# A change to a kernel

A Trainium2 kernel in raw Bass. Each change is traced through the code before it is run; then its result is given, and at the end why.

## The inputs

From the reference program:

~~~python
D_MODEL = 1024
BATCH = 1
SEQ = 512
DEPTH = 2
DEC_BATCH = 8
DEC_SEQ = 1
PAST_LEN = 1024
PAGE_SIZE = 128
HEAD_DIM = 64
H_RET = 8
H_SB = 8
RET_WIDTH = H_RET * HEAD_DIM
SB_WIDTH = H_SB * HEAD_DIM
IN0_WIDTH = 4 * RET_WIDTH + 4 * SB_WIDTH
RET_CHUNK = 128
ROPE_BASE = 10000.0
Q_BLOCK = 128
H_NSA = 16
G_NSA = 2
HPG = H_NSA // G_NSA
NSA_WIDTH = H_NSA * HEAD_DIM
KV_WIDTH = G_NSA * HEAD_DIM
IN1_SIZES = (NSA_WIDTH, KV_WIDTH, KV_WIDTH, KV_WIDTH, KV_WIDTH, KV_WIDTH, KV_WIDTH, NSA_WIDTH, 3 * H_NSA)
IN1_WIDTH = NSA_WIDTH * 2 + KV_WIDTH * 6 + 3 * H_NSA
CMP_BLOCK = 32
SEL_BLOCK = 64
TOP_N = 16
WINDOW = 512
FORCE_BONUS = 1000.0
NEG_INF = -1e30
EPS = 1e-6
kernel_name = 'hybrid_retention_stickbreak_nsa_step'
~~~

The reference program's inputs, by name, type and shape:

~~~text
x_prompt: float32 [1, 512, 1024]
x_sample: float32 [8, 1, 1024]
state_ret: float32 [8, 8, 64, 64]
cache_sb_k: float32 [80, 128, 8, 64]
cache_sb_v: float32 [80, 128, 8, 64]
cache_cmp_k: float32 [80, 128, 2, 64]
cache_cmp_v: float32 [80, 128, 2, 64]
cache_sel_k: float32 [80, 128, 2, 64]
cache_sel_v: float32 [80, 128, 2, 64]
cache_win_k: float32 [8, 512, 2, 64]
cache_win_v: float32 [8, 512, 2, 64]
page_table: int32 [8, 8]
norm0_g: float32 [1024]
w_in0: float32 [1024, 4096]
ret_gn_g: float32 [8, 64]
sb_qn_g: float32 [64]
sb_kn_g: float32 [64]
w_out0: float32 [1024, 1024]
norm1_g: float32 [1024]
w_in1: float32 [1024, 2864]
nsa_qn_g: float32 [64]
cmp_kn_g: float32 [64]
sel_kn_g: float32 [64]
win_kn_g: float32 [64]
cmp_pe: float32 [32, 64]
w_cmp_k: float32 [32, 64, 64]
w_cmp_v: float32 [32, 64, 64]
w_out1: float32 [1024, 1024]
~~~

## The kernel

This version passes the check below. Parts that the changes do not touch are left out, as marked.

~~~python
import math
from contextlib import ExitStack, contextmanager
import numpy as np
import concourse.bass as bass
from concourse import mybir
F32 = mybir.dt.float32
I32 = mybir.dt.int32
ALU = mybir.AluOpType
ACT = mybir.ActivationFunctionType
AX = mybir.AxisListType
P = 128
D = 1024
KT = D // P
SEQ = 512
NT = SEQ // P
NB = 8
PAST = 1024
PAGE = 128
NPG = PAST // PAGE
DH = 64
H = 8
HW = H * DH
NHP = H // 2
CH = 512
W0 = 8 * HW
W1 = 2864
HN = 16
G = 2
HPG = HN // G
CB = 32
NCB = PAST // CB
NPB = SEQ // CB
NSB = PAST // 64
EPS = 1e-6
NEG = -1e30
SCALE = DH ** -0.5
SQ, SK, SV, SG, RQ, RK, RV, RG = range(8)
SECTION = [(i + 4) % 8 for i in range(8)]
AUX = [("ident", P), ("tri_neg", P), ("ones_neg", P), ("strict", P), ("strict_neg", P),
# ... lines 40 to 46 left out
AT = {}
# ... lines 48 to 51 left out
NAUX = _n
# ... lines 53 to 55 left out
    def put(name, a):
        a = np.asarray(a, f)
        lo, hi = AT[name]
        c[:a.shape[0], lo:hi] = a.reshape(a.shape[0], -1)
# ... lines 60 to 100 left out
    def __init__(self, eng, sem):
        self.eng, self.sem, self.n, self.base = eng, sem, 0, 0
    def done(self, ins):
        ins.then_inc(self.sem, 1)
        self.n += 1
        self.eng.wait_ge(self.sem, self.base + self.n)
    @contextmanager
    def loop(self, count, steps):
        start = self.n
        with self.eng.Fori(0, count) as i:
            self.base, self.n = i * steps + start, 0
            yield i
            assert self.n == steps, (self.n, steps)
        self.base, self.n = 0, start + count * steps
class Marks:
    def __init__(self, sem, names):
        self.sem, self.names, self.given = sem, names, 0
    def next(self, name):
        assert self.names[self.given] == name, name
        self.given += 1
        return self.sem, 1
    def at(self, name):
        return self.sem, self.names.index(name) + 1
def build(nc, ins, outs):
    with ExitStack() as ctx:
        def sb(name, shape, dt=F32):
            return ctx.enter_context(nc.sbuf_tensor(name, shape, dt))
        def sem(name):
            return ctx.enter_context(nc.semaphore(name))
        def dram(name, shape):
            return nc.dram_tensor(name, shape, F32, kind="Internal").ap()
        ps = ctx.enter_context(nc.psum_tensor("ps", [P, 8, CH], F32))
# ... lines 133 to 136 left out
        NX, NQ, NPAGES = KT * (SEQ + NB), NB * HW, 4 * HW
        arena = sb("arena", [P, NX + NQ + NPAGES])
# ... lines 139 to 146 left out
        def cst(name, rows=P):
            lo, hi = AT[name]
            return aux[0:rows, lo:hi]
        def flat(a):
            return a.rearrange("p a b -> p (a b)")
# ... lines 152 to 159 left out
        act_step, dve_step, pool_step = sem("act_step"), sem("dve_step"), sem("pool_step")
# ... lines 161 to 181 left out
        Q1, KC, VC, KS, VS, KW, VW, GATE, BG = 0, 1024, 1152, 1280, 1408, 1536, 1664, 1792, 2816
        P_OFF, PT_OFF = 2864, 3376
        N_CMP = NB * NCB + NPB
# ... lines 185 to 192 left out
        small = work[:, 2624:2880]
        KZ = 2 * SEQ + NPB
        Kz = arena[:, 0:4 * KZ].rearrange("p (g u c) -> p g u c", g=G, u=2)
        q_tok, qTs = arena[:, 4160:4672], arena[:, 4672:5184]
        p_cmp = arena[:, 5184:5696].rearrange("p (t u n) -> p t u n", t=NT, u=2)
        p_cmpT = arena[:, 5696:6208]
# ... lines 199 to 203 left out
        p_impT = arena[:, 4864:5120].rearrange("p (j c) -> p j c", j=2)
        oT1 = arena[:, 6976:7232].rearrange("p (w c) -> p w c", w=2)
        o3 = arena[:, 7232:7616]
        o_row = arena[0:NB, 7616:8640]
        slot1 = pages[:, 1:4, :]
        wcmp = [wring[:, u].rearrange("p k c -> p (k c)").rearrange("p (l m) -> p l m", l=CB) for u in range(2)]
        d_q, d_kv, d_g, d_o = (dram("d_q", (NB, D)), dram("d_kv", (NB, G, 4, DH)), dram("d_g", (NB, 3 * HN)), dram("d_o", (NB, D)))
# ... lines 211 to 217 left out
            sem(x) for x in ("cv_turned", "cv_ready", "kz_turned", "kz_T", "kz_swapped", "kz_ready"))
        nq_staged, nq_turned, nq_T, nc_s, nc_max, nc_exp, nc_p, nc_turned, nc_T = (
            sem(x) for x in ("nq_staged", "nq_turned", "nq_T", "nc_s", "nc_max", "nc_exp", "nc_p", "nc_turned", "nc_T"))
        n_s, n_max, n_p, n_t, n_av, n_o = (sem("n_" + x) for x in ("s", "max", "p", "t", "av", "o"))
        n_pt = [sem("n_pt_sel"), sem("n_pt_win")]
        r_sent, r_back = sem("r_sent"), sem("r_back")
        marks_dve = Marks(sem("sample_dve"), ["r_dup", "r_kn", "i_zero", "r_pad", "i_max", "i_p", "i_neg", "sk_max", "sv_oT", "sv_sum", "sv_done"])
        marks_pe = Marks(sem("sample_pe"), ["r_spread", "r_turned", "i_s", "i_sum", "i_o", "sk_pturned", "sv_back"])
# ... lines 226 to 230 left out
        def sec(t, s, r=None):
            return z[0:(r or rows[t]), t, s * HW:(s + 1) * HW]
        def quarters(a, e):
            return [(c // P * 32, c, min(c + P, e)) for c in range(a, e, P)]
        def heads(a):
            return a.rearrange("p (h d) -> p h d", d=DH)
        def bc(a, shape):
            return a.broadcast_to(shape)
        def page_group(eng, name, col, dst, sem_):
            src = ins[name].rearrange("n p g d -> n p (g d)")
            for m in range(4):
                page = eng.value_load(table[0:1, bass.ds(col + m, 1)], min_val=0, max_val=src.shape[0] - 1)
                eng.dma_start(dst[:, m * P:(m + 1) * P].rearrange("p (a c) -> p a c", a=1),
                              src[bass.ds(page, 1)].rearrange("n p c -> p n c")).then_inc(sem_, 16)
# ... lines 245 to 259 left out
        def by_pair(a):
            return a.rearrange("p (b a e) -> p b a e", b=NB, a=NHP)
        with nc.Block() as block:
# ... lines 263 to 294 left out
                def store(out, src):
                    sp.dma_start(out, src).then_inc(stored, 16)
                    n_store[0] += 16
# ... lines 298 to 361 left out
            def _(pool):
# ... lines 363 to 366 left out
                def load_pages(cache, before):
                    src = ins[cache].rearrange("n p h d -> n p (h d)")
                    with pool.Fori(0, NB * NPG // 4) as r:
                        for u in range(4):
                            pool.wait_ge(page_free, r * 4 + (before + u + 1))
                            page = pool.value_load(table[0:1, bass.ds(r * 4 + u, 1)], min_val=0, max_val=src.shape[0] - 1)
                            pool.dma_start(pages[:, u:u + 1, :], src[bass.ds(page, 1)].rearrange("n p c -> p n c")
                                           ).then_inc(page_loaded[u], 16)
                load_pages("cache_sb_k", 0)
                with pool.Fori(0, NT) as t:
                    pool.wait_ge(ret_staged, t + 1)
                    nc.gpsimd.tensor_tensor(heads(kd), heads(qk_st[:, HW:2 * HW]),
                                            bc(cst("k_decay").unsqueeze(2), [P, H, DH]), ALU.mult).then_inc(ret_kd, 1)
                    pool.wait_ge(ret_kv, t + 1)
                load_pages("cache_sb_v", NB * NPG)
                pool.wait_ge(mm_done, 5 * (10 + NC1))
                nc.gpsimd.memset(wring[:], 0.0).then_inc(wz, 1)
                pool.wait_ge(wz, 1)
                for v, wname in enumerate(("w_cmp_k", "w_cmp_v")):
                    for g in range(G):
                        pool.dma_start(wcmp[v][g * DH:(g + 1) * DH, :, g * DH:(g + 1) * DH],
                                       ins[wname].rearrange("l d e -> d l e")).then_inc(wcmp_loaded[v], 16)
                for win, loaded, used in (("cache_win_k", sk_loaded, sk_turned), ("cache_win_v", sv_loaded, sv_used)):
                    with pool.Fori(0, NB) as b:
                        pool.wait_ge(used, b * 3 + 3)
                        pool.dma_start(slot1[:, 2].rearrange("p (t c) -> p t c", t=4),
                                       ins[win][bass.ds(b, 1)].rearrange("b (t p) g d -> p (b t) (g d)", p=P)).then_inc(loaded[2], 16)
            kT_s = xflat[:, 1024:1536]
            def q_s(h2):
                return xflat[:, 1536 + h2 * 512:2048 + h2 * 512]
            def sp_s(h2, s):
                off = 2560 + h2 * 1280 + [0, 512, 896, 1152][s]
                return xflat[:, off:off + (NT - s) * P]
            def a_s(h2, s):
                off = RQ * HW + h2 * HW
                return z[:, s, off:off + (NT - s) * P]
            def xk(w):
                return arena[:, 4672 + w * 512:5184 + w * 512]
            win_neg = arena[0:NB * G, 7200:7712]
            tmp3 = work[:, 2048:2560]
            o3b = small[:, 64:192]
            def nmax(u):
                return small[:, 16 + u % 8:17 + u % 8]
            def dens(u):
                t, h2, br = units[u]
                c = 32 + 6 * (t % 2) + 2 + 2 * br + h2
                return small[:, c:c + 1]
            units = [(t, h2, br) for t in range(NT) for h2 in range(2) for br in range(2)]
            blocks = [(h2, s) for h2 in range(2) for s in (3, 2, 1, 0)]
            NBK = len(blocks)
            @block.tensor
            def _(pe):
                ident = cst("ident")
                def turn(source, done_sem, ready_sem, free_sem, before):
                    for t in range(NT + 1):
                        n, r = before + t, rows[t]
                        pe.wait_ge(ready_sem, n + 1) if ready_sem is not None else None
                        if t >= 2:
                            pe.wait_ge(free_sem, n - 1)
                        for k in range(KT):
                            b = 4 + 2 * (t % 2) + k // 4
                            mm = pe.transpose(ps[:, b, (k % 4) * P:(k % 4) * P + r], source(t, k), ident[0:r, 0:r])
                        mm.then_inc(done_sem, 1)
# ... lines 430 to 490 left out
                with pe.Fori(0, NHP) as i:
# ... lines 492 to 497 left out
                    def scores(j):
                        h2, s = blocks[j]
                        pe.wait_ge(sb_sp, i * NBK + (j + 1))
                        pe.matmul(ps[:, 2 + j % 2, 0:(NT - s) * P], kT_s[:, s * P:(s + 1) * P], q_s(h2)[:, s * P:SEQ],
                                  start=True, stop=True).then_inc(sb_z, 1)
                    def values(h2):
                        pe.wait_ge(sb_a, i * NBK + (4 * h2 + 6))
                        pe.wait_ge(sb_mixed, i * 2 + (h2 + 1))
                        for t in range(NT):
                            for s in range(t + 1):
                                mm = pe.matmul(ps[:, 6, (NT * h2 + t) * DH:(NT * h2 + t + 1) * DH], a_s(h2, s)[:, (t - s) * P:(t - s + 1) * P],
                                               z[:, s, bass.ds(i * P + (SV * HW + h2 * DH), DH)], start=(s == 0), stop=(s == t))
                        mm.then_inc(sb_o, 1)
                    def sample_page(j):
                        if j % NPG == 0:
                            pe.wait_ge(ds_stage, i + 1)
                            pe.wait_ge(ds_om, i * 2 + (j // NPG + 1))
                        pe.wait_ge(page_loaded[j % 4], i * 64 + 16 * (NB * NPG // 4 + j // 4 + 1))
                        row = j % 4 * 32
                        pe.matmul(ps[row:row + 32, 7, :], a_st[:, j, :], pages[:, j % 4, :],
                                  start=(j % NPG < 4), stop=(j % NPG >= 4)).then_inc(page_free, 1)
                    scores(0)
                    scores(1)
                    for j, (h2, s) in enumerate(blocks):
                        N = (NT - s) * P
# ... lines 523 to 599 left out
                for w in range(2):
                    pe.matmul(ps[:, 5 + w, :], cst("swap"), xk(w), start=True, stop=True)
                pe.matmul(ps[:, 7, 0:NPB], cst("swap"), ckT[:, NB * NCB:N_CMP], start=True, stop=True).then_inc(kz_swapped, 1)
                pe.wait_ge(kz_ready, 1)
                pe.wait_ge(cv_ready, 1)
                with pe.Fori(0, HN // 2) as i:
                    g = i // 4
                    pe.wait_ge(nq_staged, i + 1)
                    for t in range(NT):
                        mm = pe.transpose(ps[:, 4, t * P:(t + 1) * P], q_tok[:, t * P:(t + 1) * P], ident)
                    mm.then_inc(nq_turned, 1)
                    pe.wait_ge(nq_T, i + 1)
                    for t in range(NT):
                        for h2 in range(2):
                            mm = pe.matmul(ps[:, 5, (2 * t + h2) * NPB:(2 * t + h2 + 1) * NPB], qTs[:, t * P:(t + 1) * P],
                                           Kz[:, bass.ds(g, 1), h2, 2 * SEQ:KZ], start=True, stop=True)
                    mm.then_inc(nc_s, 1)
                    def s1(u):
                        t, h2, br = units[u]
                        N = (t + 1) * P
                        pe.wait_ge(n_p, i * 16 + (u + 1))
                        pe.matmul(ps[:, u % 4, 0:N], qTs[:, t * P:(t + 1) * P], Kz[:, bass.ds(g, 1), h2, br * SEQ:br * SEQ + N],
                                  start=True, stop=True).then_inc(n_s, 1)
                    def turn_p(u):
                        t, h2, br = units[u]
                        pe.wait_ge(n_p, i * 16 + (u + 5))
                        pe.wait_ge(n_pt[br], i * 8 + (u // 2 + 1))
                        for s in range(t + 1):
                            mm = pe.transpose(ps[:, 4 + br, s * P:(s + 1) * P], z[:, u % 4, P_OFF + s * P:P_OFF + (s + 1) * P], ident)
                        mm.then_inc(n_t, 1)
                    def av(u):
                        t, h2, br = units[u]
                        pe.wait_ge(n_pt[br], i * 8 + (u // 2 + 2))
                        if u % 4 == 0:
                            pe.wait_ge(n_o, i * 4 + (t + 1))
                            pe.matmul(ps[:, 6 + t % 2, 0:P], p_cmpT[:, t * P:(t + 1) * P],
                                      cv_pair.rearrange("p (g c) -> p g c", g=G)[:, bass.ds(g, 1), :], start=True, stop=True)
                        for s in range(t + 1):
                            col = (VS, VW)[br]
                            mm = pe.matmul(ps[:, 6 + t % 2, P + br * P + h2 * DH:P + br * P + (h2 + 1) * DH],
                                           z[:, u % 4, PT_OFF + s * P:PT_OFF + (s + 1) * P],
                                           z[:, s, bass.ds(g * DH + col, DH)], start=(s == 0), stop=(s == t))
                        mm.then_inc(n_av, 1)
                    s1(0)
                    s1(1)
                    pe.wait_ge(nc_p, i + 1)
                    for t in range(NT):
                        mm = pe.transpose(ps[:, 4, t * P:(t + 1) * P], p_cmp[:, t].rearrange("p u n -> p (u n)"), ident)
                    mm.then_inc(nc_turned, 1)
                    pe.wait_ge(nc_T, i + 1)
                    for u in range(16):
                        if u + 2 < 16:
                            s1(u + 2)
                        turn_p(u)
                        if u:
                            av(u - 1)
                    av(15)
                pe.wait_ge(r_back, 48)
                pe.matmul(ps[:, 0, 0:4 * DH], cst("spread", NB * G), kn_bg, start=True, stop=True).then_inc(*marks_pe.next("r_spread"))
                pe.wait_ge(*marks_dve.at("r_dup"))
                pe.transpose(ps[:, 1, 0:P], q_dup, ident).then_inc(*marks_pe.next("r_turned"))
                pe.wait_ge(*marks_act.at("r_QT"))
                pe.matmul(ps[:, 2, 0:NB * NCB], QT, ckT[:, 0:NB * NCB], start=True, stop=True).then_inc(*marks_pe.next("i_s"))
                pe.wait_ge(*marks_dve.at("i_p"))
                for j in range(2):
                    pe.transpose(ps[:, 3, j * P:(j + 1) * P], p_imp[:, j * P:(j + 1) * P], ident)
                pe.matmul(ps[0:NB * G, 5, 0:NB * NCB], cst("group_sum"), p_imp, start=True, stop=True).then_inc(*marks_pe.next("i_sum"))
                pe.wait_ge(*marks_act.at("i_T"))
                for j in range(2):
# ... lines 669 to 681 left out
                    def turn_k(q):
                        pe.wait_ge(sk_loaded[q], (b * 64 + 64) if q < 2 else (b * 16 + 16))
                        pe.wait_ge(sk_T, b * 3 + (q + 1))
                        for m in range(4):
                            mm = pe.transpose(ps[:, 4 + q, m * P:(m + 1) * P], slot1[:, q, m * P:(m + 1) * P], ident)
                        mm.then_inc(sk_turned, 1)
# ... lines 688 to 700 left out
                with pe.Fori(0, NB) as b:
                    for q in range(3):
                        pe.wait_ge(sv_loaded[q], (b * 64 + 64) if q < 2 else (b * 16 + 16))
                        for m in range(4):
                            j = 4 * q + m
# ... lines 706 to 709 left out
                for w in range(2):
                    mm = pe.transpose(ps[:, 2, w * P:(w + 1) * P], oT1[:, w], ident)
                mm.then_inc(*marks_pe.next("sv_back"))
                pe.wait_ge(n_o, 2 + 4 * (HN // 2))
                pe.wait_ge(*marks_dve.at("sv_done"))
                turn(lambda t, k: z[0:rows[t], t, GATE + k * P:GATE + (k + 1) * P], mix_turned, None, mix_T, 5)
                pe.wait_ge(mix_T, 10)
# ... lines 717 to 720 left out
            def _(act):
                st = Steps(act, act_step)
                def rsqrt(a, n, sem_, value):
                    st.done(nc.scalar.activation(a, a, ACT.Ln, bias=EPS, scale=1.0 / n))
                    nc.scalar.activation(a, a, ACT.Exp, scale=-0.5).then_inc(sem_, 1)
                    act.wait_ge(sem_, value)
                def norm_x(layer):
                    for t in range(NT + 1):
                        r = rows[t]
                        st.done(nc.scalar.activation(work[0:r, 2 * D:3 * D], xres[0:r, t, :], ACT.Square,
                                                     accum_out=stats[0:r, 80 + t:81 + t]))
                    rsqrt(stats[:, 80:85], D, rstd_x, layer + 1)
                    for t in range(NT + 1):
                        r, n = rows[t], 5 * layer + t
                        if t >= 2:
                            act.wait_ge(xt_summed, n - 1)
                        nc.scalar.activation(work[0:r, (t % 2) * D:(t % 2 + 1) * D], xres[0:r, t, :], ACT.Copy,
                                             scale=stats[0:r, 80 + t:81 + t]).then_inc(xn_ready, 1)
                LOG_EXP = "natural_log_exp_and_others"
# ... lines 740 to 762 left out
                def softplus_tail(src, dst, sem_):
                    st.done(nc.scalar.activation(dst, src, ACT.Abs))
                    st.done(nc.scalar.activation(dst, dst, ACT.Exp, scale=-1.0))
                    nc.scalar.activation(dst, dst, ACT.Ln, bias=1.0).then_inc(sem_, 1)
# ... lines 767 to 803 left out
                    def tail_of(j):
                        h2, s = blocks[j]
                        act.wait_ge(sb_z, i * NBK + (j + 1))
                        act.wait_ge(sb_sp, i * NBK + (j + 1))
                        softplus_tail(ps[:, 2 + j % 2, 0:(NT - s) * P], (tmp, tmp2)[j % 2][:, 0:(NT - s) * P], sb_ln)
# ... lines 809 to 854 left out
                st.done(nc.scalar.activation(rk1, ps[:, 2, 0:N_CMP], ACT.Ln, bias=EPS))
                nc.scalar.activation(rk1, rk1, ACT.Exp, scale=-0.5).then_inc(cm_rstd, 1)
                with act.Fori(1, NB) as b:
                    act.wait_ge(cm_turned, b * 2 + 18)
                    page_group(act, "cache_cmp_v", b * NPG + 4, slot1[:, 1], cm_loaded[1])
                act.wait_ge(cm_proj, 2)
                nc.scalar.activation(cvT[:, 0:N_CMP], ps[:, 3, 0:N_CMP], ACT.Copy).then_inc(cvT_ready, 1)
                act.wait_ge(kz_turned, 1)
                for w in range(2):
                    nc.scalar.activation(xk(w), ps[:, w, :], ACT.Copy).then_inc(kz_T, 1)
                act.wait_ge(kz_ready, 1)
                act.sem_inc(n_p, 4)
                act.sem_inc(n_pt[1], 1)
                with st.loop(HN // 2, 0) as i:
                    nc.scalar.activation(q_tok.rearrange("p (t c) -> p t c", t=NT), z[:, 0:NT, bass.ds(i * P, P)], ACT.Copy).then_inc(nq_staged, 1)
                    act.wait_ge(nq_turned, i + 1)
                    nc.scalar.activation(qTs, ps[:, 4, :], ACT.Copy, scale=SCALE).then_inc(nq_T, 1)
                    act.wait_ge(nc_max, i + 1)
                    nc.scalar.activation(p_cmp[:, :, :, 0:NPB], p_cmp[:, :, :, 0:NPB], ACT.Exp).then_inc(nc_exp, 1)
                    act.wait_ge(nc_turned, i + 1)
                    nc.scalar.activation(p_cmpT, ps[:, 4, :], ACT.Copy).then_inc(nc_T, 1)
                    def exp(u):
                        t, h2, br = units[u]
                        N = (t + 1) * P
                        act.wait_ge(n_max, i * 16 + (u + 1))
                        act.wait_ge(n_t, i * 16 + (u + 1))
                        if u % 4 == 0:
                            act.wait_ge(n_o, i * 4 + (t + 1))
                        nc.scalar.activation(z[:, u % 4, P_OFF:P_OFF + N], ps[:, u % 4, 0:N], ACT.Exp, bias=nmax(u),
                                             accum_out=dens(u)).then_inc(n_p, 1)
                    exp(0)
                    for u in range(16):
                        t, h2, br = units[u]
                        if u + 1 < 16:
                            exp(u + 1)
                        if br == 1:
                            act.wait_ge(n_t, i * 16 + (u + 5))
                            act.wait_ge(n_av, i * 16 + (u + 1))
                            N = (t + 1) * P
                            nc.scalar.activation(z[:, u % 4, PT_OFF:PT_OFF + N], ps[:, 5, 0:N], ACT.Copy).then_inc(n_pt[1], 1)
                act.wait_ge(*marks_pe.at("r_turned"))
                nc.scalar.activation(QT, ps[:, 1, 0:P], ACT.Copy).then_inc(*marks_act.next("r_QT"))
                act.wait_ge(*marks_dve.at("i_max"))
                nc.scalar.activation(p_imp, p_imp, ACT.Exp, bias=stats[:, 4:5], accum_out=stats[:, 5:6]).then_inc(*marks_act.next("i_exp"))
                act.wait_ge(*marks_pe.at("i_sum"))
                nc.scalar.activation(arena[:, 4864:5120], ps[:, 3, 0:2 * P], ACT.Copy).then_inc(*marks_act.next("i_T"))
                act.wait_ge(*marks_dve.at("r_pad"))
                with act.Fori(0, NB) as b:
                    act.wait_ge(sk_turned, b * 3 + 2)
                    page_group(act, "cache_sel_k", b * NPG + 4, slot1[:, 1], sk_loaded[1])
                    act.wait_ge(sk_scored, b * 3 + 3)
                    nc.scalar.activation(q_st, Qpad[:, bass.ds(b * P, P)], ACT.Copy).then_inc(sk_q, 1)
                act.wait_ge(*marks_dve.at("sk_max"))
                sel, win = ps[:, 0:2, :].rearrange("p a c -> p (a c)"), ps[:, 2, :]
# ... lines 909 to 922 left out
            def _(dve):
                st = Steps(dve, dve_step)
                TT, TS, STT, RED = (nc.vector.tensor_tensor, nc.vector.tensor_scalar,
# ... lines 926 to 929 left out
                def turned_x(layer):
                    gain = cst(f"gain_in{layer}")
                    for t in range(NT + 1):
                        r, n = rows[t], 5 * layer + t
                        dve.wait_ge(xt_summed, n + 1)
                        b = 4 + 2 * (t % 2)
                        TT(xnT[:, :, t * P:t * P + r], ps[:, b:b + 2, :].rearrange("p b (k n) -> p (b k) n", k=4)[:, :, 0:r],
                           bc(gain.unsqueeze(2), [P, KT, r]), ALU.mult).then_inc(xnT_ready, 1)
# ... lines 938 to 1004 left out
                def group_norm(o, r, gate, n, sem_, wait=None):
                    mean, var = stats[0:r, 48:56], stats[0:r, 40:48]
                    st.done(RED(mean, heads(o), AX.X, ALU.add))
                    st.done(TS(mean, mean, 1.0 / DH, None, ALU.mult))
                    st.done(TT(heads(o), heads(o), bc(mean.unsqueeze(2), [r, H, DH]), ALU.subtract))
                    st.done(TT(tmp[0:r], o, o, ALU.mult))
                    RED(var, heads(tmp[0:r]), AX.X, ALU.add).then_inc(gn_sum, 1)
                    dve.wait_ge(gn_rstd, n)
                    st.done(TT(heads(o), heads(o), bc(var.unsqueeze(2), [r, H, DH]), ALU.mult))
                    st.done(TT(o, o, cst("gain_ret", r), ALU.mult))
                    TT(gate, gate, o.rearrange("p (a c) -> p a c", a=1), ALU.mult).then_inc(sem_, 1)
# ... lines 1016 to 1047 left out
                with st.loop(NHP, NBK) as i:
                    def softplus(j):
                        h2, s = blocks[j]
                        N = (NT - s) * P
                        dve.wait_ge(sb_ln, i * NBK + (j + 1))
                        st.done(STT(sp_s(h2, s), ps[:, 2 + j % 2, 0:N], 0.0, (tmp, tmp2)[j % 2][:, 0:N], ALU.max, ALU.add))
                        TT(sp_s(h2, s)[:, 0:P], sp_s(h2, s)[:, 0:P], cst("strict"), ALU.mult).then_inc(sb_sp, 1)
                    def mix(h2):
                        dve.wait_ge(sb_o, i * 2 + (h2 + 1))
                        gate = z[:, 0:NT, bass.ds(i * P + (SG * HW + h2 * DH), DH)]
                        TT(gate, gate, ps[:, 6, h2 * NT * DH:(h2 + 1) * NT * DH].rearrange("p (t d) -> p t d", d=DH), ALU.mult).then_inc(sb_mixed, 1)
                    def own_columns(b2):
                        dve.wait_ge(page_free, i * 2 * NPG + (4 + NB * NPG + NPG * (b2 + 1)))
                        TT(om[:, bass.ds(i * 2 * HW + b2 * HW, HW)], ps[:, 7, :], cst("own_head"), ALU.mult).then_inc(ds_om, 1)
# ... lines 1062 to 1077 left out
                def add_residual(n, u):
                    for t in range(NT + 1):
                        dve.wait_ge(mm_done, 5 * n + t + 1)
                        for row, a, e in (quarters(0, CH) if t == NT else [(0, 0, CH)]):
                            x = xres[0:rows[t], t, u * CH + a:u * CH + e]
                            add = TT(x, x, ps[row:row + rows[t], t, 0:e - a], ALU.add)
                        add.then_inc(bank_free, 1)
# ... lines 1085 to 1088 left out
                def squares(a, t, col, n):
                    r = rows[t]
                    x = z[0:r, t, a:a + n * DH]
                    st.done(TT(tmp3[0:r, 0:n * DH], x, x, ALU.mult))
                    return RED(stats[0:r, col:col + n], heads(tmp3[0:r, 0:n * DH]), AX.X, ALU.add)
                def scaled(a, t, col, n, gain):
                    r = rows[t]
                    x = heads(z[0:r, t, a:a + n * DH])
                    st.done(TT(x, x, bc(stats[0:r, col:col + n].unsqueeze(2), [r, n, DH]), ALU.mult))
                    return TT(x, x, bc(cst(gain, r).unsqueeze(1), [r, n, DH]), ALU.mult)
# ... lines 1099 to 1166 left out
                st.done(nc.vector.memset(small[:, 32:44], 1.0))
                nc.vector.memset(arena[:, 5184:5696], 0.0).then_inc(kz_ready, 1)
                dve.wait_ge(kz_ready, 1)
                dve.sem_inc(n_pt[0], 1)
                dve.sem_inc(n_o, 2)
                dve.sem_inc(n_t, 4)
                dve.sem_inc(n_av, 4)
                with st.loop(HN // 2, 5 + 16 + 4 * 4) as i:
                    pc = p_cmp[:, :, :, 0:NPB]
                    cs = small[:, 0:8].rearrange("p (t u) -> p t u", t=NT)
                    dve.wait_ge(nc_s, i + 1)
                    st.done(TT(pc, ps[:, 5, 0:P].rearrange("p (t u n) -> p t u n", t=NT, u=2),
                               bc(cst("cmp_neg").rearrange("p (t n) -> p t n", t=NT).unsqueeze(2), [P, NT, 2, NPB]), ALU.add))
                    st.done(RED(cs, pc, AX.X, ALU.max))
                    TT(pc, pc, bc(cs.unsqueeze(3), [P, NT, 2, NPB]), ALU.subtract).then_inc(nc_max, 1)
                    dve.wait_ge(nc_exp, i + 1)
                    st.done(RED(cs, pc, AX.X, ALU.add))
                    st.done(nc.vector.reciprocal(cs, cs))
                    st.done(TT(pc, pc, bc(cs.unsqueeze(3), [P, NT, 2, NPB]), ALU.mult))
                    TT(pc, pc, bc(cst("cmp_one").rearrange("p (t n) -> p t n", t=NT).unsqueeze(2), [P, NT, 2, NPB]), ALU.mult).then_inc(nc_p, 1)
                    def row_max(u):
                        t, h2, br = units[u]
                        N = (t + 1) * P
                        dve.wait_ge(n_s, i * 16 + (u + 1))
                        st.done(TT(ps[:, u % 4, t * P:N], ps[:, u % 4, t * P:N], cst("causal_neg"), ALU.add))
                        RED(nmax(u), ps[:, u % 4, 0:N], AX.X, ALU.max, negate=True).then_inc(n_max, 1)
                    def combine(t):
                        dve.wait_ge(n_av, i * 16 + (4 * t + 8))
                        d, c = small[:, 32 + 6 * (t % 2):38 + 6 * (t % 2)], small[:, 48:54]
                        gates = z[:, t, bass.ds(i * 6 + BG, 6)].rearrange("p (u x) -> p x u", x=3)
                        st.done(nc.vector.reciprocal(c, d))
                        st.done(TT(c.rearrange("p (x u) -> p x u", u=2), c.rearrange("p (x u) -> p x u", u=2), gates, ALU.mult))
                        TT(o3.rearrange("p (x d) -> p x d", x=6), ps[:, 6 + t % 2, 0:3 * P].rearrange("p (x d) -> p x d", x=6),
                           bc(c.unsqueeze(2), [P, 6, DH]), ALU.mult).then_inc(n_o, 1)
                        dve.wait_ge(n_o, i * 4 + (t + 3))
                        st.done(RED(o3b, o3.rearrange("p (x c) -> p c x", x=3), AX.X, ALU.add))
                        gate = z[:, t:t + 1, bass.ds(i * P + GATE, P)]
                        st.done(TT(gate, gate, o3b.rearrange("p (a c) -> p a c", a=1), ALU.mult))
                    row_max(0)
                    for u in range(16):
                        t, h2, br = units[u]
                        if u + 1 < 16:
                            row_max(u + 1)
                        if br == 0:
                            dve.wait_ge(n_t, i * 16 + (u + 5))
                            dve.wait_ge(n_av, i * 16 + (u + 1))
                            N = (t + 1) * P
                            nc.vector.tensor_copy(z[:, u % 4, PT_OFF:PT_OFF + N], ps[:, 4, 0:N]).then_inc(n_pt[0], 1)
                        if u % 4 == 1 and u > 4:
                            combine(u // 4 - 1)
                    combine(3)
                dve.wait_ge(r_back, 48)
                st.done(nc.vector.memset(Qpad, 0.0))
                dve.wait_ge(*marks_pe.at("r_spread"))
                st.done(nc.vector.tensor_copy(kn_bh, ps[:, 0, 0:4 * DH]))
                st.done(TS(q_bh, q_bh, SCALE, None, ALU.mult))
                for g in range(G):
                    ts = TS(q_dup[:, g * DH:(g + 1) * DH], q_bh, cst("own_group")[:, g:g + 1], None, ALU.mult)
                    st.done(ts) if g == 0 else ts.then_inc(*marks_dve.next("r_dup"))
                for w in range(2):
                    st.done(TT(small[:, 96:160], q_bh, kn_bh[:, 2 * w * DH:(2 * w + 1) * DH], ALU.mult))
                    red = RED(stats[:, 6 + w:7 + w], small[:, 96:160], AX.X, ALU.add)
                    st.done(red) if w == 0 else red.then_inc(*marks_dve.next("r_kn"))
                st.done(nc.vector.memset(win_neg, 0.0))
                nc.vector.memset(win_neg[:, 0:1], NEG).then_inc(*marks_dve.next("i_zero"))
# ... lines 1232 to 1290 left out
SHAPES = {
# ... lines 1292 to 1295 left out
DIRECT = ["x_prompt", "x_sample", "state_ret", "cache_sb_k", "cache_sb_v", "cache_cmp_k", "cache_cmp_v",
          "cache_sel_k", "cache_sel_v", "cache_win_k", "cache_win_v", "page_table", "w_in0", "w_out0",
          "w_in1", "w_cmp_k", "w_cmp_v", "w_out1"]
KV = (1, SEQ, G, DH)
KVS = (NB, 1, G, DH)
WB = (NB, 512, G, DH)
OUTS = [(1, SEQ, D), (NB, 1, D), (1, H, DH, DH), (NB, H, DH, DH), (1, SEQ, H, DH), (1, SEQ, H, DH),
        (NB, 1, H, DH), (NB, 1, H, DH), KV, KV, KV, KV, KV, KV, KVS, KVS, KVS, KVS, WB, WB]
def parameters(aux, inputs):
    def put(name, a):
        lo, hi = AT[name]
        aux[:, lo:hi] = a
# ... lines 1308 to 1316 left out
def kernel(**inputs):
    import concourse.bacc as bacc
    from concourse.bass_utils import run_bass_kernel_spmd
    inputs = {k: np.asarray(v) for k, v in inputs.items()}
    arrays = {name: np.ascontiguousarray(inputs[name]) for name in DIRECT}
    arrays["aux"] = parameters(constants(), inputs)
    nc = bacc.Bacc("TRN2", target_bir_lowering=False, num_devices=1)
    ins = {k: nc.dram_tensor(k, a.shape, mybir.dt.from_np(a.dtype), kind="ExternalInput").ap() for k, a in arrays.items()}
    outs = {f"o{i}": nc.dram_tensor(f"o{i}", s, F32, kind="ExternalOutput").ap() for i, s in enumerate(OUTS)}
    build(nc, ins, outs)
    r = run_bass_kernel_spmd(nc, [arrays], core_ids=[0])
    return tuple(r.results[0][f"o{i}"] for i in range(len(OUTS)))
~~~

## The check

Each version is built for the chip and then run in the instruction-level simulator with its race detector on. The run must end, and the outputs must be finite and agree with the reference within bounds. A version can fail by a data race, a semaphore race, a deadlock, NaN or inf, wrong values, a read of memory that it has not written, or a refusal by the build. The simulator fills memory that was never written with NaN and refuses most reads of bytes that still belong to an earlier tile. The race detector takes semaphore waits and drains, with what follows from them, as order. Queue order serves between TensorE's matmuls and transposes, except in the row-tile case below; on another engine it does not order a compute instruction's write after an earlier compute instruction's read, whatever the distance. It also counts as data races, when nothing orders them, two engines on one PSUM bank and 32-partition quadrant, reads included; two matmuls from different row tiles of one tiling mode into one bank and quadrant; and two Pool instructions in which different Q7 cores both read or both write the same 16 partitions, the cores being counted from each operand's start partition. A wait on an engine's compute instruction covers its earlier compute instructions. Most reads of SBUF or PSUM bytes last written under another tensor's name are refused, padding included.

## Change 1, to the kernel above

~~~diff
--- before.py
+++ after.py
@@ -204,6 +204,8 @@
         p_impT = arena[:, 4864:5120].rearrange("p (j c) -> p j c", j=2)
         oT1 = arena[:, 6976:7232].rearrange("p (w c) -> p w c", w=2)
         o3 = arena[:, 7232:7616]
+        o3s = arena[:, 7232:8000].rearrange("p (b c) -> p b c", b=2)
+        o3b = small[:, 64:192]
         o_row = arena[0:NB, 7616:8640]
         slot1 = pages[:, 1:4, :]
         wcmp = [wring[:, u].rearrange("p k c -> p (k c)").rearrange("p (l m) -> p l m", l=CB) for u in range(2)]
@@ -218,8 +220,7 @@
             sem(x) for x in ("cv_turned", "cv_ready", "kz_turned", "kz_T", "kz_swapped", "kz_ready"))
         nq_staged, nq_turned, nq_T, nc_s, nc_max, nc_exp, nc_p, nc_turned, nc_T = (
             sem(x) for x in ("nq_staged", "nq_turned", "nq_T", "nc_s", "nc_max", "nc_exp", "nc_p", "nc_turned", "nc_T"))
-        n_s, n_max, n_p, n_t, n_av, n_o = (sem("n_" + x) for x in ("s", "max", "p", "t", "av", "o"))
-        n_pt = [sem("n_pt_sel"), sem("n_pt_win")]
+        n_s, n_max, n_p, n_t, n_pt, n_av, n_o, n_mix = (sem("n_" + x) for x in ("s", "max", "p", "t", "pt", "av", "o", "mix"))
         r_sent, r_back = sem("r_sent"), sem("r_back")
         marks_dve = Marks(sem("sample_dve"), ["r_dup", "r_kn", "i_zero", "r_pad", "i_max", "i_p", "i_neg", "sk_max", "sv_oT", "sv_sum", "sv_done"])
         marks_pe = Marks(sem("sample_pe"), ["r_spread", "r_turned", "i_s", "i_sum", "i_o", "sk_pturned", "sv_back"])
@@ -386,6 +387,16 @@
                     for g in range(G):
                         pool.dma_start(wcmp[v][g * DH:(g + 1) * DH, :, g * DH:(g + 1) * DH],
                                        ins[wname].rearrange("l d e -> d l e")).then_inc(wcmp_loaded[v], 16)
+                st = Steps(pool, pool_step)
+                pool.sem_inc(n_mix, 2)
+                with st.loop(HN // 2, 2 * NT) as i:
+                    for t in range(NT):
+                        pool.wait_ge(n_o, i * 4 + (t + 3))
+                        st.done(nc.gpsimd.tensor_tensor(o3b, o3s[:, t % 2, 0:P], o3s[:, t % 2, P:2 * P], ALU.add))
+                        st.done(nc.gpsimd.tensor_tensor(o3b, o3b, o3s[:, t % 2, 2 * P:3 * P], ALU.add))
+                        gate = z[:, t:t + 1, bass.ds(i * P + GATE, P)]
+                        nc.gpsimd.tensor_tensor(gate, gate, o3b.rearrange("p (a c) -> p a c", a=1), ALU.mult).then_inc(n_mix, 1)
+                        pool.wait_ge(n_mix, i * 4 + (t + 3))
                 for win, loaded, used in (("cache_win_k", sk_loaded, sk_turned), ("cache_win_v", sv_loaded, sv_used)):
                     with pool.Fori(0, NB) as b:
                         pool.wait_ge(used, b * 3 + 3)
@@ -404,7 +415,6 @@
                 return arena[:, 4672 + w * 512:5184 + w * 512]
             win_neg = arena[0:NB * G, 7200:7712]
             tmp3 = work[:, 2048:2560]
-            o3b = small[:, 64:192]
             def nmax(u):
                 return small[:, 16 + u % 8:17 + u % 8]
             def dens(u):
@@ -602,36 +612,40 @@
                 pe.matmul(ps[:, 7, 0:NPB], cst("swap"), ckT[:, NB * NCB:N_CMP], start=True, stop=True).then_inc(kz_swapped, 1)
                 pe.wait_ge(kz_ready, 1)
                 pe.wait_ge(cv_ready, 1)
+                def turn_q():
+                    for t in range(NT):
+                        mm = pe.transpose(ps[:, 3, t * P:(t + 1) * P], q_tok[:, t * P:(t + 1) * P], ident)
+                    mm.then_inc(nq_turned, 1)
+                pe.wait_ge(nq_staged, 1)
+                turn_q()
                 with pe.Fori(0, HN // 2) as i:
                     g = i // 4
-                    pe.wait_ge(nq_staged, i + 1)
-                    for t in range(NT):
-                        mm = pe.transpose(ps[:, 4, t * P:(t + 1) * P], q_tok[:, t * P:(t + 1) * P], ident)
-                    mm.then_inc(nq_turned, 1)
-                    pe.wait_ge(nq_T, i + 1)
-                    for t in range(NT):
-                        for h2 in range(2):
-                            mm = pe.matmul(ps[:, 5, (2 * t + h2) * NPB:(2 * t + h2 + 1) * NPB], qTs[:, t * P:(t + 1) * P],
-                                           Kz[:, bass.ds(g, 1), h2, 2 * SEQ:KZ], start=True, stop=True)
-                    mm.then_inc(nc_s, 1)
                     def s1(u):
                         t, h2, br = units[u]
                         N = (t + 1) * P
-                        pe.wait_ge(n_p, i * 16 + (u + 1))
-                        pe.matmul(ps[:, u % 4, 0:N], qTs[:, t * P:(t + 1) * P], Kz[:, bass.ds(g, 1), h2, br * SEQ:br * SEQ + N],
-                                  start=True, stop=True).then_inc(n_s, 1)
+                        pe.wait_ge(n_p, i * 16 + (u + 2 if u > 2 else 4))
+                        pe.matmul(ps[:, u % 3, 0:N], qTs[:, t * P:(t + 1) * P], Kz[:, bass.ds(g, 1), h2, br * SEQ:br * SEQ + N],
+                                  start=True, stop=False)
+                        pe.matmul(ps[:, u % 3, t * P:N], ident, cst("causal_neg"), start=False, stop=True).then_inc(n_s, 1)
                     def turn_p(u):
                         t, h2, br = units[u]
                         pe.wait_ge(n_p, i * 16 + (u + 5))
-                        pe.wait_ge(n_pt[br], i * 8 + (u // 2 + 1))
+                        pe.wait_ge(n_pt, i * 16 + (u + 1))
                         for s in range(t + 1):
                             mm = pe.transpose(ps[:, 4 + br, s * P:(s + 1) * P], z[:, u % 4, P_OFF + s * P:P_OFF + (s + 1) * P], ident)
                         mm.then_inc(n_t, 1)
+                    def turn_c():
+                        pe.wait_ge(nc_p, i + 1)
+                        for t in range(NT):
+                            mm = pe.transpose(ps[:, 3, t * P:(t + 1) * P], p_cmp[:, t].rearrange("p u n -> p (u n)"), ident)
+                        mm.then_inc(nc_turned, 1)
                     def av(u):
                         t, h2, br = units[u]
-                        pe.wait_ge(n_pt[br], i * 8 + (u // 2 + 2))
+                        pe.wait_ge(n_pt, i * 16 + (u + 3))
                         if u % 4 == 0:
                             pe.wait_ge(n_o, i * 4 + (t + 1))
+                        if u % 4 == 3:
+                            pe.wait_ge(nc_T, i + 1)
                             pe.matmul(ps[:, 6 + t % 2, 0:P], p_cmpT[:, t * P:(t + 1) * P],
                                       cv_pair.rearrange("p (g c) -> p g c", g=G)[:, bass.ds(g, 1), :], start=True, stop=True)
                         for s in range(t + 1):
@@ -640,19 +654,28 @@
                                            z[:, u % 4, PT_OFF + s * P:PT_OFF + (s + 1) * P],
                                            z[:, s, bass.ds(g * DH + col, DH)], start=(s == 0), stop=(s == t))
                         mm.then_inc(n_av, 1)
+                    pe.wait_ge(nq_T, i + 1)
                     s1(0)
+                    for t in range(NT):
+                        for h2 in range(2):
+                            c = (2 * t + h2) * NPB
+                            mm = pe.matmul(ps[:, 3, c:c + NPB], qTs[:, t * P:(t + 1) * P],
+                                           Kz[:, bass.ds(g, 1), h2, 2 * SEQ:KZ], start=True, stop=True)
+                    mm.then_inc(nc_s, 1)
                     s1(1)
-                    pe.wait_ge(nc_p, i + 1)
-                    for t in range(NT):
-                        mm = pe.transpose(ps[:, 4, t * P:(t + 1) * P], p_cmp[:, t].rearrange("p u n -> p (u n)"), ident)
-                    mm.then_inc(nc_turned, 1)
-                    pe.wait_ge(nc_T, i + 1)
+                    s1(2)
                     for u in range(16):
-                        if u + 2 < 16:
-                            s1(u + 2)
+                        if u + 3 < 16:
+                            s1(u + 3)
                         turn_p(u)
+                        if u == 2:
+                            turn_c()
                         if u:
                             av(u - 1)
+                        if u == 14:
+                            pe.wait_ge(nc_T, i + 1)
+                            pe.wait_ge(nq_staged, i + 2)
+                            turn_q()
                     av(15)
                 pe.wait_ge(r_back, 48)
                 pe.matmul(ps[:, 0, 0:4 * DH], cst("spread", NB * G), kn_bg, start=True, stop=True).then_inc(*marks_pe.next("r_spread"))
@@ -710,7 +733,7 @@
                 for w in range(2):
                     mm = pe.transpose(ps[:, 2, w * P:(w + 1) * P], oT1[:, w], ident)
                 mm.then_inc(*marks_pe.next("sv_back"))
-                pe.wait_ge(n_o, 2 + 4 * (HN // 2))
+                pe.wait_ge(n_mix, 2 + 4 * (HN // 2))
                 pe.wait_ge(*marks_dve.at("sv_done"))
                 turn(lambda t, k: z[0:rows[t], t, GATE + k * P:GATE + (k + 1) * P], mix_turned, None, mix_T, 5)
                 pe.wait_ge(mix_T, 10)
@@ -864,15 +887,11 @@
                     nc.scalar.activation(xk(w), ps[:, w, :], ACT.Copy).then_inc(kz_T, 1)
                 act.wait_ge(kz_ready, 1)
                 act.sem_inc(n_p, 4)
-                act.sem_inc(n_pt[1], 1)
-                with st.loop(HN // 2, 0) as i:
-                    nc.scalar.activation(q_tok.rearrange("p (t c) -> p t c", t=NT), z[:, 0:NT, bass.ds(i * P, P)], ACT.Copy).then_inc(nq_staged, 1)
-                    act.wait_ge(nq_turned, i + 1)
-                    nc.scalar.activation(qTs, ps[:, 4, :], ACT.Copy, scale=SCALE).then_inc(nq_T, 1)
-                    act.wait_ge(nc_max, i + 1)
-                    nc.scalar.activation(p_cmp[:, :, :, 0:NPB], p_cmp[:, :, :, 0:NPB], ACT.Exp).then_inc(nc_exp, 1)
-                    act.wait_ge(nc_turned, i + 1)
-                    nc.scalar.activation(p_cmpT, ps[:, 4, :], ACT.Copy).then_inc(nc_T, 1)
+                act.sem_inc(n_pt, 2)
+                nc.scalar.activation(q_tok.rearrange("p (t c) -> p t c", t=NT), z[:, 0:NT, 0:P], ACT.Copy).then_inc(nq_staged, 1)
+                act.wait_ge(nq_turned, 1)
+                nc.scalar.activation(qTs, ps[:, 3, :], ACT.Copy, scale=SCALE).then_inc(nq_T, 1)
+                with act.Fori(0, HN // 2) as i:
                     def exp(u):
                         t, h2, br = units[u]
                         N = (t + 1) * P
@@ -880,18 +899,30 @@
                         act.wait_ge(n_t, i * 16 + (u + 1))
                         if u % 4 == 0:
                             act.wait_ge(n_o, i * 4 + (t + 1))
-                        nc.scalar.activation(z[:, u % 4, P_OFF:P_OFF + N], ps[:, u % 4, 0:N], ACT.Exp, bias=nmax(u),
+                        nc.scalar.activation(z[:, u % 4, P_OFF:P_OFF + N], ps[:, u % 3, 0:N], ACT.Exp, bias=nmax(u),
                                              accum_out=dens(u)).then_inc(n_p, 1)
                     exp(0)
+                    exp(1)
                     for u in range(16):
                         t, h2, br = units[u]
-                        if u + 1 < 16:
-                            exp(u + 1)
-                        if br == 1:
-                            act.wait_ge(n_t, i * 16 + (u + 5))
-                            act.wait_ge(n_av, i * 16 + (u + 1))
-                            N = (t + 1) * P
-                            nc.scalar.activation(z[:, u % 4, PT_OFF:PT_OFF + N], ps[:, 5, 0:N], ACT.Copy).then_inc(n_pt[1], 1)
+                        N = (t + 1) * P
+                        if u + 2 < 16:
+                            exp(u + 2)
+                        if u == 0:
+                            act.wait_ge(nc_max, i + 1)
+                            nc.scalar.activation(p_cmp[:, :, :, 0:NPB], p_cmp[:, :, :, 0:NPB], ACT.Exp).then_inc(nc_exp, 1)
+                        act.wait_ge(n_t, i * 16 + (u + 5))
+                        act.wait_ge(n_av, i * 16 + (u + 1))
+                        nc.scalar.activation(z[:, u % 4, PT_OFF:PT_OFF + N], ps[:, 4 + br, 0:N], ACT.Copy).then_inc(n_pt, 1)
+                        if u == 2:
+                            act.wait_ge(nc_turned, i + 1)
+                            nc.scalar.activation(p_cmpT, ps[:, 3, :], ACT.Copy).then_inc(nc_T, 1)
+                        if u == 8:
+                            nc.scalar.activation(q_tok.rearrange("p (t c) -> p t c", t=NT), z[:, 0:NT, bass.ds(i * P + P, P)],
+                                                 ACT.Copy).then_inc(nq_staged, 1)
+                        if u == 14:
+                            act.wait_ge(nq_turned, i + 2)
+                            nc.scalar.activation(qTs, ps[:, 3, :], ACT.Copy, scale=SCALE).then_inc(nq_T, 1)
                 act.wait_ge(*marks_pe.at("r_turned"))
                 nc.scalar.activation(QT, ps[:, 1, 0:P], ACT.Copy).then_inc(*marks_act.next("r_QT"))
                 act.wait_ge(*marks_dve.at("i_max"))
@@ -1167,54 +1198,51 @@
                 st.done(nc.vector.memset(small[:, 32:44], 1.0))
                 nc.vector.memset(arena[:, 5184:5696], 0.0).then_inc(kz_ready, 1)
                 dve.wait_ge(kz_ready, 1)
-                dve.sem_inc(n_pt[0], 1)
                 dve.sem_inc(n_o, 2)
                 dve.sem_inc(n_t, 4)
                 dve.sem_inc(n_av, 4)
-                with st.loop(HN // 2, 5 + 16 + 4 * 4) as i:
+                with st.loop(HN // 2, 5 + 4 * 2) as i:
                     pc = p_cmp[:, :, :, 0:NPB]
                     cs = small[:, 0:8].rearrange("p (t u) -> p t u", t=NT)
-                    dve.wait_ge(nc_s, i + 1)
-                    st.done(TT(pc, ps[:, 5, 0:P].rearrange("p (t u n) -> p t u n", t=NT, u=2),
-                               bc(cst("cmp_neg").rearrange("p (t n) -> p t n", t=NT).unsqueeze(2), [P, NT, 2, NPB]), ALU.add))
-                    st.done(RED(cs, pc, AX.X, ALU.max))
-                    TT(pc, pc, bc(cs.unsqueeze(3), [P, NT, 2, NPB]), ALU.subtract).then_inc(nc_max, 1)
-                    dve.wait_ge(nc_exp, i + 1)
-                    st.done(RED(cs, pc, AX.X, ALU.add))
-                    st.done(nc.vector.reciprocal(cs, cs))
-                    st.done(TT(pc, pc, bc(cs.unsqueeze(3), [P, NT, 2, NPB]), ALU.mult))
-                    TT(pc, pc, bc(cst("cmp_one").rearrange("p (t n) -> p t n", t=NT).unsqueeze(2), [P, NT, 2, NPB]), ALU.mult).then_inc(nc_p, 1)
+                    def cmp_max():
+                        dve.wait_ge(nc_s, i + 1)
+                        st.done(TT(pc, ps[:, 3, 0:P].rearrange("p (t u n) -> p t u n", t=NT, u=2),
+                                   bc(cst("cmp_neg").rearrange("p (t n) -> p t n", t=NT).unsqueeze(2), [P, NT, 2, NPB]), ALU.add))
+                        st.done(RED(cs, pc, AX.X, ALU.max))
+                        TT(pc, pc, bc(cs.unsqueeze(3), [P, NT, 2, NPB]), ALU.subtract).then_inc(nc_max, 1)
+                    def cmp_weights():
+                        dve.wait_ge(nc_exp, i + 1)
+                        st.done(RED(cs, pc, AX.X, ALU.add))
+                        st.done(nc.vector.reciprocal(cs, cs))
+                        st.done(TT(pc, pc, bc(cs.unsqueeze(3), [P, NT, 2, NPB]), ALU.mult))
+                        TT(pc, pc, bc(cst("cmp_one").rearrange("p (t n) -> p t n", t=NT).unsqueeze(2), [P, NT, 2, NPB]), ALU.mult).then_inc(nc_p, 1)
                     def row_max(u):
                         t, h2, br = units[u]
-                        N = (t + 1) * P
                         dve.wait_ge(n_s, i * 16 + (u + 1))
-                        st.done(TT(ps[:, u % 4, t * P:N], ps[:, u % 4, t * P:N], cst("causal_neg"), ALU.add))
-                        RED(nmax(u), ps[:, u % 4, 0:N], AX.X, ALU.max, negate=True).then_inc(n_max, 1)
+                        RED(nmax(u), ps[:, u % 3, 0:(t + 1) * P], AX.X, ALU.max, negate=True).then_inc(n_max, 1)
                     def combine(t):
                         dve.wait_ge(n_av, i * 16 + (4 * t + 8))
+                        dve.wait_ge(n_mix, i * 4 + (t + 1))
                         d, c = small[:, 32 + 6 * (t % 2):38 + 6 * (t % 2)], small[:, 48:54]
                         gates = z[:, t, bass.ds(i * 6 + BG, 6)].rearrange("p (u x) -> p x u", x=3)
                         st.done(nc.vector.reciprocal(c, d))
                         st.done(TT(c.rearrange("p (x u) -> p x u", u=2), c.rearrange("p (x u) -> p x u", u=2), gates, ALU.mult))
-                        TT(o3.rearrange("p (x d) -> p x d", x=6), ps[:, 6 + t % 2, 0:3 * P].rearrange("p (x d) -> p x d", x=6),
+                        TT(o3s[:, t % 2].rearrange("p (x d) -> p x d", x=6), ps[:, 6 + t % 2, 0:3 * P].rearrange("p (x d) -> p x d", x=6),
                            bc(c.unsqueeze(2), [P, 6, DH]), ALU.mult).then_inc(n_o, 1)
                         dve.wait_ge(n_o, i * 4 + (t + 3))
-                        st.done(RED(o3b, o3.rearrange("p (x c) -> p c x", x=3), AX.X, ALU.add))
-                        gate = z[:, t:t + 1, bass.ds(i * P + GATE, P)]
-                        st.done(TT(gate, gate, o3b.rearrange("p (a c) -> p a c", a=1), ALU.mult))
                     row_max(0)
+                    row_max(1)
+                    row_max(2)
+                    cmp_max()
                     for u in range(16):
-                        t, h2, br = units[u]
-                        if u + 1 < 16:
-                            row_max(u + 1)
-                        if br == 0:
-                            dve.wait_ge(n_t, i * 16 + (u + 5))
-                            dve.wait_ge(n_av, i * 16 + (u + 1))
-                            N = (t + 1) * P
-                            nc.vector.tensor_copy(z[:, u % 4, PT_OFF:PT_OFF + N], ps[:, 4, 0:N]).then_inc(n_pt[0], 1)
+                        if u + 3 < 16:
+                            row_max(u + 3)
+                        if u == 1:
+                            cmp_weights()
                         if u % 4 == 1 and u > 4:
                             combine(u // 4 - 1)
                     combine(3)
+                dve.wait_ge(n_mix, 2 + 4 * (HN // 2))
                 dve.wait_ge(r_back, 48)
                 st.done(nc.vector.memset(Qpad, 0.0))
                 dve.wait_ge(*marks_pe.at("r_spread"))
~~~

### Trace

1. Hunks in order.
- Adds `o3s` (arena 7232:8000, two slots of 384) and moves `o3b` up.
- Merges `n_pt` into one semaphore and adds `n_mix`.
- New Pool loop: sums the three branches from `o3s` into `o3b`, gates `z`; uses `pool_step`, `n_o`, `n_mix`.
- The old `o3b` line is removed.
- PE: `turn_q` into bank 3 as a prologue; `s1` uses banks `u % 3` with the mask added by matmul; `turn_c` into bank 3; new `n_pt` counts; the compressed matmul into bank 6/7 moves to `u % 4 == 3`.
- PE order: `s1` three ahead, compressed scores into bank 3, `turn_q` at u=14.
- The final PE wait moves to `n_mix`.
- ACT: prologue, `n_pt` preset 2, all PT copies, `p_cmpT` at u=2, `q_tok` at u=8, `qTs` at u=14.
- DVE: no PT copies, no mask add, `combine` writes `o3s`, step count 13, final `n_mix` wait.

2. Score banks. `n_p` is 4+16i+u+1 after exp(u). `s1(u)`, u>2, waits for 16i+u+2, which is exp(u-3), the last reader of bank u%3. exp(u-3) itself follows `row_max(u-3)` through `n_max`. For u≤2 the wait 16i+4 is exp(15) of the previous trip, and is the preset at i=0. `row_max(u)` waits on `n_s`, attached to the second matmul. That matmul has `start=False` onto columns t*P:N which the first has just written with `start=True`, so it adds `ident.T @ causal_neg`. At t=3 N=512, one bank.

3. `n_pt` is 2+16i+u+1 after copy(u). `turn_p(u)` waits for 16i+u+1, copy(u-2), same `br` and bank 4+br. `av(u)` waits for 16i+u+3, copy(u). Copy(u) waits for `n_t` 16i+u+5 (turn_p(u), preset 4) and `n_av` 16i+u+1 (av(u-4), last reader of slot u%4). At i=7, u=15: `av` needs 130, and the total is 2+128=130.

4. Is there a cycle? PE: s1(0), scores, s1(1), s1(2), s1(3) needs exp(0), turn_p(0), s1(4), turn_p(1), av(0), s1(5), turn_p(2), turn_c. ACT: exp0, exp1, exp2, compressed exp (`nc_max`), copy0. DVE gives `nc_max` after row_max(0..2) and `nc_s`, all before s1(3). `cmp_weights` follows row_max(3), row_max(4); s1(4) needs only exp(1). ACT exp(3) comes after copy0, and copy0 needs turn_p(0) only. `turn_c` needs `nc_p`, available once s1(4) is done. exp(4) waits for `n_o` 4i+2, met by combine(3) of the previous trip. exp(8) waits for 4i+3, combine(0), placed at u=5 after row_max(8). s1(8) is issued at u=5 and needs exp(5); av(3) is issued at u=4 and needs copy(3) and `nc_T`, both before exp(6) on ACT. All are reachable. av(8) and exp(12) follow the same pattern. At u=14 `nq_staged` i+2 was given at u=8; ACT waits for `nq_turned` after copy(14), and `turn_q` follows av(13), needing only copy(13). No cycle appears.

5. Bank 3 users in turn. `turn_q` → `qTs` copy by `nq_turned`. Scores follow `pe.wait_ge(nq_T, i + 1)`. `cmp_max` waits on `nc_s`. `turn_c` waits on `nc_p`, a later DVE instruction than the PSUM read. The `p_cmpT` copy waits on `nc_turned`, and the next `turn_q` on `nc_T`. The prologue `turn_q` against the `cvT` copy from bank 3: `nq_staged` 1 is a later ACT instruction and covers it. After the loop the i=7 `qTs` copy reads bank 3; the `p_imp` transposes wait on `i_p`. ACT's `i_exp` comes later than that copy, but the DVE lines linking it to `i_p` are left out. The chain through `r_QT` is printed: PE waits on that later ACT instruction before the transposes.

6. ACT writes after reads on other engines. `qTs` rewritten at u=14: the last readers are s1(15), issued at u=12, before `turn_q`, so `nq_turned` covers them. `q_tok` rewritten at u=8: the previous `turn_q` was waited for through `nq_turned`; its own-engine earlier write is covered through PE. `p_cmpT` rewritten at u=2 after `nc_turned`, later on PE than av(15) of the previous trip. At i=7 the staging reads `z` columns 1024:1152, the KC section, which is written data and unused. `pc` rewritten by `cmp_max` follows `nc_s`, after the previous `turn_c`.

7. `cs` and `nmax` on DVE. `cmp_max` ends with a subtract reading `cs` that increments `nc_max`; `cmp_weights` waits on `nc_exp`, which follows it. The last read of `cs` is stepped. `nmax(u)` slot u%8 was read by exp(u-8); `row_max(u)` follows s1(u), which waited for exp(u-3). For u≤2 exp(15) covers it. `dens` slots are rewritten by exp(4t) after `n_o` 4i+t+1, combine(t-2). Step count: 2+3+4×2=13, equal to `5 + 4 * 2`.

8. Does the moved compressed matmul spoil accumulation in bank 6/7? It has `start=True` at u%4==3 before that unit's own group; groups of u%4=0..2 are finished. The Trainium skill, PSUM — Partial Sum Buffer, states that `first_mm` clears bits and not data, so the finished columns stay. The bank guard `n_o` 4i+t+1 at u%4==0 precedes it on PE. `cv_ready` was waited for before the loop.

9. Pool loop. `n_o` 4i+t+3 is combine(t): preset 2 plus 4i+t+1. `n_mix` preset 2; `combine(t)` waits for 4i+t+1, Pool's tile t-2, same slot t%2. Pool waits on its own `n_mix` 4i+t+3 before rewriting `o3b`. Steps 2×4=8 match. All operands are SBUF and start at partition 0, so each Q7 core keeps its 16 partitions, and consecutive instructions are stepped. `gate` has a register offset, as a [P,1,128] view. Earlier use of `pool_step` is not in the printed lines; lines 363 to 366 are left out. `sem_inc(n_mix, 2)` is followed by Pool's own increments only after `n_o` 3, which needs combine(0) past its wait for 1, so values 1 and 2 are met by the preset alone.

10. Does Pool reach the loop? Before it come the `wring` memset and the weight DMAs, which precede the phase. After it come the window loads, waiting on `sk_turned` and `sv_used`, which belong to the later sample phase. The earlier writes of the gate columns and of `small[:, 64:192]` reach Pool through `n_o` from DVE.

11. Later overlap. `o3s` reaches 8000, over `win_neg`, `o3` and `o_row`, all of `arena`. `small[:, 96:160]` overlaps `o3b`. DVE waits `n_mix` 34 before those writes; PE waits 34 before reading the gate. Writers of `o_row` on other engines are left out. Banks 4/5 after the loop are covered by `r_QT` or av(15); bank 0 `r_spread` follows turn_p(15), which waited for exp(15).

12. Two engines on one bank: exp(u) and `row_max(u)` are ordered by `n_max`; banks 4/5 now have ACT as sole reader; banks 6/7 DVE only. No unordered pair was found. The riskiest new access is Pool's read of `o3s` against the next DVE write and the later `win_neg` memset, closed by `dve.wait_ge(n_mix, i * 4 + (t + 1))` and the final wait for 34. The version is expected to pass.

Verdict before the run: it passes the check (chance of passing: 66 in 100).

### Result

The version passed the check.

## Why change 1 passed

A near version failed with a data race:

~~~text
PsumBankConflict: PSUM bank conflict (core 0): Activation READ(ps) and the earlier PE WRITE(ps) both use PSUM bank 6, partitions 0-31, and nothing orders them: the earlier instruction is PE instruction #1855 and engine Activation is only synchronized with PE instructions through #1850.
Prior Instruction I-2337 :  PE Matmult wait:S[n_pt]>=R[PE_tmp_2283] out=[dt.float32@ps_set+3264:[[4096, 128], [1, 64]]] in=[dt.float32@z_set:R[PE_tmp_2306][[20480, 128], [1, 64]], dt.float32@z_set+11568:[[20480, 128], [1, 128]]] start_tensor_calc=True stop_tensor_calc=True tile_size=(128, 128) tile_position=(0, 0)  update:S[n_av]++1
[cut]
~~~

From that version to this one (the hunks that bear on the fault; 8 others are left out):

~~~diff
--- before.py
+++ after.py
@@ -624,8 +624,8 @@
                         t, h2, br = units[u]
                         N = (t + 1) * P
-                        pe.wait_ge(n_p, i * 16 + (u + 1))
-                        pe.matmul(ps[:, u % 4, 0:N], qTs[:, t * P:(t + 1) * P], Kz[:, bass.ds(g, 1), h2, br * SEQ:br * SEQ + N],
+                        pe.wait_ge(n_p, i * 16 + (u + 2 if u > 2 else 4))
+                        pe.matmul(ps[:, u % 3, 0:N], qTs[:, t * P:(t + 1) * P], Kz[:, bass.ds(g, 1), h2, br * SEQ:br * SEQ + N],
                                   start=True, stop=False)
-                        pe.matmul(ps[:, u % 4, t * P:N], ident, cst("causal_neg"), start=False, stop=True).then_inc(n_s, 1)
+                        pe.matmul(ps[:, u % 3, t * P:N], ident, cst("causal_neg"), start=False, stop=True).then_inc(n_s, 1)
                     def turn_p(u):
                         t, h2, br = units[u]
@@ -635,8 +635,9 @@
                             mm = pe.transpose(ps[:, 4 + br, s * P:(s + 1) * P], z[:, u % 4, P_OFF + s * P:P_OFF + (s + 1) * P], ident)
                         mm.then_inc(n_t, 1)
-                    def turn_c(t):
+                    def turn_c():
                         pe.wait_ge(nc_p, i + 1)
-                        pe.wait_ge(nc_T, i * 4 + (t + 1))
-                        pe.transpose(ps[:, 6 + t % 2, 3 * P:4 * P], p_cmp[:, t].rearrange("p u n -> p (u n)"), ident).then_inc(nc_turned, 1)
+                        for t in range(NT):
+                            mm = pe.transpose(ps[:, 3, t * P:(t + 1) * P], p_cmp[:, t].rearrange("p u n -> p (u n)"), ident)
+                        mm.then_inc(nc_turned, 1)
                     def av(u):
                         t, h2, br = units[u]
@@ -669,9 +669,10 @@
                             s1(u + 3)
                         turn_p(u)
-                        if u % 4 == 2:
-                            turn_c(u // 4)
+                        if u == 2:
+                            turn_c()
                         if u:
                             av(u - 1)
                         if u == 14:
+                            pe.wait_ge(nc_T, i + 1)
                             pe.wait_ge(nq_staged, i + 2)
                             turn_q()
@@ -915,7 +915,7 @@
                         act.wait_ge(n_av, i * 16 + (u + 1))
                         nc.scalar.activation(z[:, u % 4, PT_OFF:PT_OFF + N], ps[:, 4 + br, 0:N], ACT.Copy).then_inc(n_pt, 1)
-                        if u % 4 == 2:
-                            act.wait_ge(nc_turned, i * 4 + (t + 1))
-                            nc.scalar.activation(p_cmpT[:, t * P:(t + 1) * P], ps[:, 6 + t % 2, 3 * P:4 * P], ACT.Copy).then_inc(nc_T, 1)
+                        if u == 2:
+                            act.wait_ge(nc_turned, i + 1)
+                            nc.scalar.activation(p_cmpT, ps[:, 3, :], ACT.Copy).then_inc(nc_T, 1)
                         if u == 8:
                             nc.scalar.activation(q_tok.rearrange("p (t c) -> p t c", t=NT), z[:, 0:NT, bass.ds(i * P + P, P)],
~~~

The most exposed place was the ScalarE copy into `p_cmpT`, now made mid-loop while TensorE keeps writing the output banks. The deciding rule is stated by the check and by the Trainium skill, PSUM — Partial Sum Buffer: two engines may not touch one bank and quadrant unordered, even at disjoint columns.

The near version transposed into `ps[:, 6 + t % 2, 3 * P:4 * P]`, and ScalarE copied from there after waiting on `nc_turned` alone. The `av` matmuls that follow `turn_c` write bank 6 too. The message's output offset 3264 is 6×512+192, bank 6, column 192, and its input offset 11568 is 2×4096+`PT_OFF`. With start and stop both set, that is `av(2)` at t=0. It waits on `n_pt`, which orders it after the PT copy but not against the `p_cmpT` copy behind it.

This version rotates the scores over `u % 3`, which frees bank 3. `turn_c` writes `ps[:, 3, t * P:(t + 1) * P]`, the copy reads `ps[:, 3, :]` after `act.wait_ge(nc_turned, i + 1)`, and the next TensorE write there, `turn_q` at `u == 14`, stands behind `pe.wait_ge(nc_T, i + 1)`. No `av` touches bank 3. On a chip: not run.

The trace in hindsight. Steps 5 and 12 decided it: every user of bank 3 is chained by a wait, and banks 6/7 have VectorE as their one reader in the loop. Step 12 named `o3s` as riskiest; the near version broke at the `p_cmpT` copy.

Step 4 is false at "copy0 needs turn_p(0) only": it also waits for `n_av` 16i+1, which is av(12) of the previous trip, or the preset at i=0. No cycle follows from that.

Step 6 (the KC columns being written), step 9 (earlier use of `pool_step`), step 10 (earlier writers of the gate columns) and step 11 (writers of `o_row`) rested on left-out lines; the pass settles them for the check.

To carry over. When a transpose and its PSUM copy move into a pipelined loop, list every TensorE write to that whole bank between the signalling instruction and the copy's completion. Free columns in a bank that matmuls are still writing give no protection.
